# A change to a kernel

A Trainium2 kernel in raw Bass. Each change is traced through the code before it is run; then its result is given, and at the end why.

## The inputs

From the reference program:

~~~python
D_MODEL = 1024
BATCH = 1
SEQ = 256
DEPTH = 2
N_A_LAYERS = DEPTH // 2
N_B_LAYERS = DEPTH - N_A_LAYERS
RET_HEADS = 4
RET_QK_DIM = D_MODEL // RET_HEADS
RET_V_DIM = 2 * RET_QK_DIM
RET_CHUNK = 128
RET_THETA = 10000.0
RET_IN_WIDTH = 2 * RET_HEADS * RET_QK_DIM + 2 * RET_HEADS * RET_V_DIM
DIFF_HEADS = 8
DIFF_HEAD_DIM = D_MODEL // (2 * DIFF_HEADS)
DIFF_V_DIM = 2 * DIFF_HEAD_DIM
ROPE_THETA = 500000.0
ROPE_DIM = DIFF_HEAD_DIM // 4
Q_BLOCK = 128
PEER_HEADS = 8
PEER_N_KEYS = 128
PEER_N_EXPERTS = PEER_N_KEYS * PEER_N_KEYS
PEER_KEY_DIM = 256
PEER_TOPK = 16
PEER_CHUNK = 128
DN_ALPHA = (2 * DEPTH) ** 0.25
DN_BETA = (8 * DEPTH) ** -0.25
LN_EPS = 1e-5
DEPTH_2 = 1
CHUNK = 64
D_A = D_MODEL // 2
N_A = 64
H_A = D_A // N_A
LORA_W = max(32, int(round(1.8 * D_A ** 0.5 / 32)) * 32)
LORA_A = max(32, int(round(1.8 * D_A ** 0.5 / 32)) * 32)
LORA_G = max(32, int(round(0.6 * D_A ** 0.8 / 32)) * 32)
LNX_EPS = 64e-5
D_B = D_MODEL // 2
HD_B = 64
def setup_inputs(seed=0):
    out = dict(first_inputs(seed))
    for name, value in second_inputs(seed + 1).items():
        if name != "x":
            out[name + "_2"] = value
    return out
def setup_inputs(seed=0):
    import zlib
    import numpy as np
    out = dict(_drawn_inputs(seed))
    spreads = {}
    factors = {'diff_subln_g': 6.605,
     'rwkv_w_up_2': 8.0,
     'rwkv_a0_2': 5.395,
     'rwkv_k_k_2': 4.751,
     'rwkv_k_a_2': 3.59,
     'rwkv_lnx_g_2': 4.011,
     'rwkv_lnx_b_2': 8.0,
     'fox_q_norm_2': 7.01,
     'fox_k_norm_2': 7.829,
     'ffn2_norm_2': 3.04}
    for name, (base, spread) in spreads.items():
        noise = np.random.default_rng([zlib.crc32(name.encode()), seed]).standard_normal(out[name].shape)
        drawn = base * np.exp(spread * noise) if base else spread * noise
        out[name] = __import__('jax').numpy.asarray(drawn.astype(out[name].dtype))
    for name, factor in factors.items():
        out[name] = (out[name] * factor).astype(out[name].dtype)
    return out
~~~

## The kernel

This version passes the check below. Parts that the changes do not touch are left out, as marked.

~~~python
import math
from contextlib import ExitStack
import numpy as np
import concourse.bass as bass
from concourse import mybir
F32 = mybir.dt.float32
U32 = mybir.dt.uint32
FR = mybir.dt.float32r
ALU = mybir.AluOpType
ACT = mybir.ActivationFunctionType
AX = mybir.AxisListType.X
T = 256
# ... lines 13 to 26 left out
GATE_TILE = 62
# ... lines 28 to 46 left out
def weight_tiles():
    out = []
    def add(name, idx, by="V"):
        out.append((name, idx, by))
    def peer(l):
        for i in range(16):
            add("peer_q", l * 16 + i, "V" if i else "P")
        for i in range(128):
            add("peer_u", l * 128 + i, "V" if i < 3 else "P")
# ... lines 56 to 96 left out
TILE = {(name, idx): i for i, (name, idx, _) in enumerate(TILES)}
# ... lines 98 to 102 left out
    def done(self, ins, *name):
        ins.then_inc(self.sem, 1)
        self.n += 1
        if name:
            self.value[name] = self.n
# ... lines 108 to 115 left out
def b3(ap, shape, at):
    return ap.unsqueeze(at).broadcast_to(shape)
def as32(ap):
    return ap.bitcast(F32)
def program(nc, A, out):
    ctx = ExitStack()
    with ctx:
        def sb(name, n):
            return ctx.enter_context(nc.sbuf_tensor(name, [128, n], F32))
        def sem(name):
            return ctx.enter_context(nc.semaphore(name))
        def both(name, n):
            at = -(-nc.sbuf_base // 32) * 32
            t = sb(name, n)
            return t, nc.alloc_sbuf_tensor_at(name + "_r", [128, n], FR, offset=at)
        def sbr(name, n):
            return ctx.enter_context(nc.sbuf_tensor(name, [128, n], FR))
        W, WF = both("W", 32768)
        ring, low_part = zip(*[both(f"ring{i}", UNIT) for i in range(NR)])
        hi = [sbr(f"hi{i}", UNIT) for i in range(NH)]
        xTt, xTr = both("xT", 4096)
        xt = sb("x", 2048)
        oht, ohr = both("oht", 2048)
        gbt = xTt[:, 0:2048]
        con = sb("con", NCON)
        col = sb("col", NCOL)
# ... lines 142 to 147 stand in the diff
        def C(name, w=None):
            return con[:, CON[name]:CON[name] + (w or CONW[name])]
        ident = C("ident")
        iota = C("iota")
        def pc(name, i=0, rows=slice(0, 128)):
            return col[rows, COLS[name] + i:COLS[name] + i + 1]
        def prow(r, n):
            return A["prow"][r:r + 1, 0:n].broadcast_to([128, n])
        class Area:
            def __init__(self, at=0):
                self.top = at
            def __call__(self, n, at=None):
                if at is not None:
                    self.top = at
                o = self.top
                self.top += n
                assert self.top <= 32768, self.top
                return W[:, o:o + n]
# ... lines 166 to 171 left out
        mm = Signal(sem("s_matmul"))
# ... lines 173 to 185 left out
        def at(signal, *name):
            return signal.sem, 0 if counting[0] else signal.value[name]
# ... lines 188 to 191 left out
        def loaded(name):
            return load_sem.get(name) or (s_out, 0)
        bank_of, held, before, emptied = {}, [None] * 8, {}, {}
        def ps(*name):
            return psum[bank_of[name]]
# ... lines 197 to 208 left out
        Wv = W[:, :].rearrange("p (a t) -> p a t", t=256)
# ... lines 210 to 218 left out
        P_keys = W[:, 0:2 * UNIT]
        sv3 = selT[:, :].rearrange("p (z t) -> p z t", z=3)
        P_oh = [oht[:, q * 1024:q * 1024 + 1024].rearrange("p (s z n) -> p s z n", s=4, z=2) for q in range(2)]
# ... lines 222 to 268 left out
        M_ar = W[:, 0:4096].rearrange("p (z u n) -> p u z n", z=2, u=16)
# ... lines 270 to 306 left out
            return z.rearrange("p (j t) -> p j t", j=2)
        def tok3(z, tt, c):
            return z[:, tt, c * 128:c * 128 + 128]
        def weave(parts):
            parts = list(parts)
            while parts:
                for q in list(parts):
                    if next(q, "end") == "end":
                        parts.remove(q)
        def diff_turn(nb, n):
            streams = ((1, 0, 0), (1, 1, 1), (0, 0, 2), (0, 1, 0))
            return [(tt, u, nb * 4 + u * 2 + m) for tt, u, o in streams for m in range(2) if o + 3 * m == n]
        def groups(k):
            return (k % 2 * 2, k % 2 * 2 + 1)
        def fox_turn(n):
            return [(n // 4, n % 4)] if 0 <= n < 8 else []
# ... lines 323 to 333 stand in the diff
                    pe.wait_ge(*emptied[before[name]])
                return psum[b]
            def parts(stage, src, nchunk, among=tuple(range(8)), first=0, ready=None):
                for c in range(first, nchunk, 2):
                    b = bank(stage, "T", c, among=among)
                    if ready is not None:
                        pe.wait_ge(*ready(c))
                    for j in range(2):
                        for tt in range(2):
                            ins = pe.transpose(b[:, j * 256 + tt * 128:j * 256 + tt * 128 + 128], src(tt, c + j), ident)
                    mm.done(ins, stage, "T", c)
            def mat_t(tiles, stage, *name, among=tuple(range(8)), first=False, behind=None):
                b = bank(*name, among=among)
                for j, i in enumerate(tiles):
                    n = NTH[i] % NH
                    o = b[:, j * 256:j * 256 + 256]
                    pe.wait_ge(*low(i))
                    for k in range(8):
                        if first and j == 0 and k % 2 == 0:
                            pe.wait_ge(*at(dve, stage, "Tl", k))
                        h, l = hi[n][:, k * 128:k * 128 + 128], low_part[i % NR][:, k * 128:k * 128 + 128]
                        pe.matmul(o, h, xT[:, k, 0:256], start=k == 0, stop=False)
                        pe.matmul(o, h, xT[:, k, 256:512], start=False, stop=False)
                        ins = pe.matmul(o, l, xT[:, k, 0:256], start=False, stop=k == 7)
                    mm.done(ins, "eaten", i)
                    if j == 1:
# ... lines 360 to 367 stand in the diff
                    if first and k % 2 == 0:
                        pe.wait_ge(*at(dve, stage, "Tl", k))
                    h, l = hi[n][:, k * 128:k * 128 + 128], low_part[i % NR][:, k * 128:k * 128 + 128]
                    pe.matmul(b, h, xT[:, k, :], start=k == 0, stop=k == 7, skip_group_check=True)
                    ins = pe.matmul(b[:, 0:256], l, xT[:, k, 0:256], start=False, stop=k == 7, skip_group_check=True)
                mm.done(ins, "eaten", i)
                mm.also(*name)
            def mat_n(tiles, stage, *name, among=tuple(range(8)), first=False):
                bs = [bank(*name, tt, among=among) for tt in range(2)]
                for q, i in enumerate(tiles):
                    n = NTH[i] % NH
                    pe.wait_ge(*low(i))
                    if first:
                        pe.wait_ge(*at(dve, stage, "Tl", 2 * q))
                    for k in range(2):
                        for tt in range(2):
# ... lines 384 to 394 left out
            def row_part(b, v, i, q, first, last):
# ... lines 396 to 398 left out
                pe.matmul(b, ah, h, start=first, stop=False)
# ... lines 400 to 404 left out
            def mat_out_steps(name, tiles, lhs, ready, among=tuple(range(8)), ahead=None, fine=False):
                bs = [bank(name, k, among=among) for k in range(4)]
# ... lines 407 to 435 left out
            def retention():
# ... lines 437 to 439 left out
                for h in range(4):
                    for z in range(2):
                        mat_t([TILE["ret_qk", (h * 2 + z) * 2 + j] for j in range(2)], "x0", "ret_qk", h, z, first=h + z == 0)
# ... lines 443 to 447 left out
                    b = bank("ret_s", h)
# ... lines 449 to 457 left out
                    ys = [bank("ret_y", h, tt) for tt in range(2)]
# ... lines 459 to 469 left out
            def peer(l):
                parts(("peer", l), lambda tt, c: tok3(x, tt, c), 8, ready=lambda c: at(dve, "norm", l, 0, 3 if c else 2))
                for i in range(16):
                    mat_w(TILE["peer_q", l * 16 + i], ("peer", l), "peer_q", l, i, first=i == 0)
                B7 = tuple(range(7))
                mm.done(pe.matmul(bank("peer_iota", l, among=(7,))[:, 0:128], ident, iota, start=True, stop=True), "peer_iota", l)
                pe.wait_ge(*at(dve, "peer_q", l, 15))
                pe.wait_ge(s_keys, 32 * (l + 1))
                for tt in range(2):
                    for g in range(4):
                        b = bank("peer_s", l, tt, g, among=B7)
                        for j in range(4):
                            hp = g * 4 + j
                            o = (hp % 8) * 128
                            ins = pe.matmul(b[:, j * 128:j * 128 + 128], P_qT[:, hp, tt * 128:tt * 128 + 128],
                                            P_keys[:, hp // 8 * UNIT + o:hp // 8 * UNIT + o + 128], start=True, stop=True)
# ... lines 486 to 492 stand in the diff
                    mm.done(ins, "peer_g", l, g)
                for i in range(0, 128, 2):
                    for tt in range(2):
                        if i == PICK_TILE[tt]:
                            b = bank("peer_pick", l, tt, among=B7)
                            pe.wait_ge(*at(dve, "picks", l, tt))
# ... lines 499 to 507 stand in the diff
                HI4, LO4 = (4, 5, 6, 7), (0, 1, 2, 3)
                parts("diff", lambda tt, c: tok3(x, tt, c), 8, ready=lambda c: at(dve, "norm", 0, 1, 3 if c else 2))
                def group(z, nb):
                    yield from mat_n([TILE[D_names[z], nb * 4 + j] for j in range(4)], "diff", "diff_p", z, nb,
                                     first=z + nb == 0, among=HI4)
                def turned(z, nb):
                    name = ("diff_q", "diff_k")[z]
                    pe.wait_ge(*at(dve, "diff_rope", z, nb))
                    parts(name, lambda tt, c: tok3(D_nat[z], tt, c), nb * 4 + 4, among=LO4, first=nb * 4)
                def scores(tt, u, h):
                    own = (tt * 2 + u,)
                    kw = 128 * (tt + 1)
                    b = bank("diff_s", tt, h, among=own)
                    ins = pe.matmul(b[:, 0:kw], D_qT[0:64, h, tt * 128:tt * 128 + 128], D_kT[0:64, h, 0:kw], start=True, stop=True)
                    mm.done(ins, "diff_s0", tt, h)
# ... lines 523 to 526 left out
                def weights(tt, u, h):
                    a2 = D_hd[tt, u][2]
                    b = bank("diff_t", tt, h, among=(tt * 2 + u,))
# ... lines 530 to 533 left out
                def outputs(tt, u, h):
                    aT = D_hd[tt, u][3]
                    ob = bank("diff_o", tt, h, among=(tt * 2 + u,))
# ... lines 537 to 554 left out
                def out_ahead(k):
                    if k == 4:
                        pe.wait_ge(*at(dve, "diff_norm", 1))
                        parts("diff_oT", lambda tt, c: tok3(D_o, tt, c), 8, among=LO4, first=4)
# ... lines 559 to 587 left out
            def ffn(n):
                parts(("ffn", n), lambda tt, c: tok3(F_xs, tt, c), 8, ready=lambda c: at(dve, "rms", ("ffn", n), 1, c // 4))
                for i in range(44):
                    mat_w(TILE[f"f{n}_13", i], ("ffn", n), "ffn", n, i, first=i == 0)
                mat_out(("ffn_out", n), [TILE[f"f{n}_2", i] for i in range(22)], lambda k: F_hid[:, k, :],
                        lambda k: [at(dve, "hidden", n, k)])
            def mixer():
                parts("mix", lambda tt, c: tok3(M_xs, tt, c), 8, ready=lambda c: at(dve, "rms", "mix", 1, c // 4))
                RW, FX, LATE = (0, 1, 2, 3), (4, 5, 6, 7), (4, 5, 6, 7)
                def prod(name, lhs, rhs, g):
                    b = bank(*name, among=RW)
# ... lines 599 to 601 left out
                def shift(i):
                    mat_t([TILE["in_shift", 2 * SHIFT[i] + j] for j in range(2)], "mix", "shift", i, among=RW, first=i == 0)
                def head_sums(name, src):
                    for c in range(0, 4, 2):
                        b = bank(name, c, among=FX)
# ... lines 607 to 616 left out
                for c in range(0, 4, 2):
                    for name, wt, rows, chunk in (("w_up", M_upt, slice(0, 32), 12), ("a_up", M_upt, slice(32, 64), 12),
                                                  ("g_up", M_gpt, slice(0, 96), 13)):
                        b = bank(name, c, among=FX if c else RW)
# ... lines 621 to 627 left out
                b = bank("kk2", among=FX)
# ... lines 629 to 634 left out
                for c in range(0, 4, 2):
                    b = bank("kk_all", c, among=FX)
# ... lines 637 to 646 left out
                b = bank("fox_f", among=FX)
# ... lines 648 to 655 left out
                def chunk_values():
                    for g in range(2):
                        b = bank("Vs", g, among=RW)
# ... lines 659 to 661 left out
                def products(g):
                    for name, l in (("LB", M_bBD), ("X0", None), ("MK", M_kBD)):
                        if l is None:
                            prod((name, g), lambda i: M_aBD[:, i, :], lambda i: M_bBD[:, i, :], g)
                            continue
                        for half in range(2):
                            b = bank(name, g, half, among=RW)
# ... lines 669 to 673 left out
                def half_step(k):
# ... lines 675 to 678 left out
                    if k < 8:
                        z, g = k // 4, k % 4
                        b = bank("bdT", z, g, among=RW)
# ... lines 682 to 691 left out
                def scores(tt, hp):
                    kw = 128 * (tt + 1)
                    b = bank("fox_s", tt, hp, among=(6,))
                    for m_ in range(2):
# ... lines 696 to 702 left out
                        ins = pe.matmul(ov, row.broadcast_to([8, 128]), M_fz[1][:, 0:kw], start=False, stop=True)
                        mm.done(ins, "fox_s" if m_ else "fox_s0", tt, hp)
                def weights(tt, hp):
                    b = bank("fox_t", tt, hp, among=RW)
# ... lines 707 to 712 left out
                def outputs(tt, hp):
                    if hp == 0:
                        bank("fox_o", tt, among=(7,))
# ... lines 716 to 767 left out
                for n in range(4):
                    S = M_S[n % 2]
                    b = bank("R", n, among=RW)
# ... lines 771 to 780 left out
                    b = bank("SA", n, among=RW)
# ... lines 782 to 787 left out
                    if n < 3:
                        b = bank("dS", n, among=RW)
# ... lines 790 to 796 left out
                    b = bank("Y", n, among=RW)
# ... lines 798 to 807 left out
                    if n:
                        last = bank("yT", n - 1, among=RW)
# ... lines 810 to 813 left out
                bs = [bank("rw_out", q, among=RW) for q in range(2)]
# ... lines 815 to 823 left out
                bs += [bank("rw_out", q, among=RW) for q in range(2, 4)]
# ... lines 825 to 836 left out
                def mixed(nh):
                    pe.wait_ge(*at(dve, "mixed", nh))
                    parts("mixT", lambda tt, c: tok3(M_ga, tt, c), nh * 4 + 4, among=LATE, first=nh * 4)
# ... lines 840 to 850 left out
        def scalar_program(a):
            todo = [0]
            def step(*args, name=(), **kw):
                a.wait_ge(act.sem, act.n)
                act.done(a.activation(*args, **kw), *name)
            def split(i):
                while todo[0] < len(SPLIT) and SPLIT[todo[0]] <= i:
# ... lines 858 to 861 left out
                    hid.done(a.activation(hi[m % NH][:, :], ring[j % NR][:, :], ACT.Copy), j)
                    todo[0] += 1
            def parts(stage, nchunk, dst, gain=None, first=0):
                for c in range(first, nchunk, 2):
                    pv = j2(ps(stage, "T", c))
                    a.wait_ge(*at(mm, stage, "T", c))
                    if gain is None:
                        act.done(a.activation(dst[:, c:c + 2, 0:256], pv, ACT.Copy), stage, "Th", c)
                    else:
                        for j in range(2):
                            act.done(a.activation(dst[:, c + j, 0:256], pv[:, j, :], ACT.Identity, scale=gain(c + j)),
                                     stage, "Th", c)
            def natural(stage, nchunk, dst, first=0):
                for c in range(first + 2, nchunk, 4):
                    a.wait_ge(*at(mm, stage, "T", c))
                    act.done(a.activation(dst[:, c:c + 2, :], j2(ps(stage, "T", c)), ACT.Copy), stage, "Tn", c)
# ... lines 878 to 884 left out
            def retention():
                parts("x0", 8, xT)
                for h in range(4):
# ... lines 888 to 894 left out
                    for tt in range(2):
                        a.wait_ge(*at(mm, "ret_v", h))
                        act.done(a.activation(R_v[tt], ps("ret_v", h, tt), ACT.Copy), "ret_v", h, tt)
# ... lines 898 to 902 left out
                        if h:
                            a.wait_ge(*at(dve, "ret_yn", h - 1))
                        act.done(a.activation(R_sg[tt], ps("ret_g", h, tt), ACT.Silu), "ret_g", h, tt)
                        empties(act, "ret_g", h, tt)
                for i in range(16):
                    split(TILE["ret_out", i] + 2)
                    if i == 3:
                        parts(("ret", 3), 4, R_ygT[:, 12:16, :])
            def peer(l):
                parts(("peer", l), 8, xT)
                for i in range(16):
                    split(TILE["peer_q", l * 16 + i] + 2)
                for tt in range(2):
                    for g in range(4):
                        a.wait_ge(*at(mm, "peer_s", l, tt, g))
# ... lines 918 to 933 stand in the diff
                exps = {EXP_TILE[tt]: tt for tt in range(2)}
                for i in range(128):
                    if i in exps:
# ... lines 937 to 944 stand in the diff
                        n = (t1 - t0) * 2
                        act.done(a.activation(W[:, t0 * 256:t1 * 256].rearrange("p (n i) -> p n i", n=n), b3(iota, [128, n, 128], 1),
# ... lines 947 to 953 stand in the diff
                    split(TILE["peer_v", l * 128 + k] + 2)
            def softmax(name, s, p, kw, mx, ss):
                a.wait_ge(*at(dve, "max", *name))
                for m in range(2):
                    act.done(a.activation(p[:, m, 0:kw], s[:, m, 0:kw], ACT.Exp, bias=mx[:, m:m + 1], scale=0.125,
                                          accum_out=ss[:, m:m + 1]), "exp", *name)
            def diff():
                parts("diff", 8, xT)
                a.wait_ge(*at(dve, "lam_in"))
                act.done(a.activation(D_ls[:, 2:4], D_ls[:, 0:2], ACT.Exp), "lam")
                def group(z, nb):
                    for j in range(4):
                        split(TILE[D_names[z], nb * 4 + j] + 2)
                        if j < 3:
                            yield
                    for tt in range(2):
                        a.wait_ge(*at(mm, "diff_p", z, nb))
                        act.done(a.activation(D_nat[z][:, tt, nb * 512:nb * 512 + 512], ps("diff_p", z, nb, tt), ACT.Copy),
                                 "diff_p", z, nb, tt)
                        empties(act, "diff_p", z, nb, tt)
                def weights(tt, u, h):
                    kw = 128 * (tt + 1)
                    a.wait_ge(*at(mm, "diff_t", tt, h))
                    act.done(a.activation(D_hd[tt, u][3][:, 0:kw], ps("diff_t", tt, h)[:, 0:kw], ACT.Copy), "diff_aT", tt, h)
# ... lines 978 to 981 left out
                def outputs(tt, u, h):
# ... lines 983 to 985 left out
                    act.done(a.activation(D_o[:, tt, h * 128:h * 128 + 128], o, ACT.Copy))
# ... lines 987 to 1009 left out
                natural("diff_q", 8, D_qT, first=4)
                next(values)
                natural("diff_k", 8, D_kT, first=4)
# ... lines 1013 to 1021 left out
                parts("diff_oT", 8, D_oT, lambda c: pc("dsub"), first=4)
                for i in range(4, 8):
                    split(TILE["diff_out", i] + 2)
            def ffn(n, after):
# ... lines 1026 to 1028 left out
                def cut(i):
                    a.wait_ge(*at(dve, "gated_h", n, i))
                    act.done(a.activation(F_hid[:, i, 0:256], F_t2[i % 2], ACT.Copy), "hidden", n, i)
# ... lines 1032 to 1041 left out
            def mixer():
# ... lines 1043 to 1047 left out
                def shifted(i):
# ... lines 1049 to 1051 left out
                    for j in range(2):
                        act.done(a.activation(M_P[:, p0 + j, :], ps("shift", i)[:, j * 256:j * 256 + 256], ACT.Identity,
                                              scale=pc("omu", p0 + j)), "shift", i)
                def fox_tile(i):
                    split(TILE["in_fox", i] + 2)
                def fox_out(z):
                    for tt in range(2):
                        a.wait_ge(*at(mm, "fox_p", z))
                        act.done(a.activation(M_fnat[z][:, tt, :], ps("fox_p", z, tt), ACT.Copy), "fox_p", z, tt)
# ... lines 1061 to 1066 left out
                def block_diagonal(i, src, *name, **kw):
                    for h in range(2):
                        act.done(a.activation(M_BD[i][h * 64:h * 64 + 64, :, h * 64:h * 64 + 64], u16(src, h), ACT.Copy, **kw), *name)
# ... lines 1070 to 1081 left out
                for c in range(0, 4, 2):
# ... lines 1083 to 1089 left out
                    act.done(a.activation(c4(M_gT)[:, c:c + 2, :], j2(ps("g_up", c)), ACT.Copy), "g_up", c)
                    empties(act, "g_up", c)
                a.wait_ge(act.sem, act.n)
                for c in range(4):
                    act.done(a.activation(c4(M_tmp)[:, c, :], c4(M_av)[:, c, :], ACT.Identity, scale=pc("ka", c), bias=pc("oka", c)), "ka")
# ... lines 1095 to 1098 left out
                for c in range(4):
                    act.done(a.activation(c4(M_kn)[:, c, :], M_P[:, 4 + c, :], ACT.Square, scale=pc("kk", c)), "kk_sq")
# ... lines 1101 to 1104 left out
                act.done(a.activation(M_eP, M_eP, ACT.Exp, scale=DECAY), "decay_p")
# ... lines 1106 to 1110 left out
                act.done(a.activation(M_eL, M_Lc, ACT.Exp, scale=DECAY), "decay_l")
                shift_tile(5, 1)
                act.done(a.activation(M_eN, M_Lc, ACT.Exp, scale=-DECAY), "decay_n")
# ... lines 1114 to 1126 left out
                block_diagonal(0, M_eP, scale=-1.0)
# ... lines 1128 to 1144 left out
                step(M_fz[1], M_fz[1], ACT.Exp, scale=-1.0)
                step(M_fz[1], M_fz[1], ACT.Ln, bias=1.0, name=("fox_ln",))
                for name, dst, gain in (("fox_q", M_fqT, "fq"), ("fox_k", M_fkT, "fk")):
                    a.wait_ge(*at(mm, name, "T", 2))
                    act.done(a.activation(dst[:, 2:4, :], j2(ps(name, "T", 2)), ACT.Copy, scale=pc(gain)), name, "Tn", 2)
                    empties(act, name, "T", 2)
                def half_step(k):
                    lev = k // 2
                    for g in groups(k):
                        a.wait_ge(*at(mm, "T1", lev, g))
                        act.done(a.activation(h2(M_T1, g), ps("T1", lev, g), ACT.Copy), "T1", lev, g)
                        empties(act, "T1", lev, g)
                    if k < 8:
                        z, g = k // 4, k % 4
                        a.wait_ge(*at(mm, "bdT", z, g))
                        act.done(a.activation((M_bBD, M_kBD)[z][:, g * 4:g * 4 + 4, :].rearrange("p u n -> p (u n)"), ps("bdT", z, g),
                                              ACT.Copy), "bdT", z, g)
                        empties(act, "bdT", z, g)
                def weights(tt, hp):
                    kw = 128 * (tt + 1)
                    a.wait_ge(*at(mm, "fox_t", tt, hp))
                    act.done(a.activation(M_oaT[:, :, 0:kw], ps("fox_t", tt, hp).rearrange("p (m k) -> p m k", m=2)[:, :, 0:kw],
                                          ACT.Copy), "fox_aT", tt, hp)
# ... lines 1168 to 1184 left out
                def whole(n):
                    t = slice(n * 64, n * 64 + 64)
                    a.wait_ge(*at(dve, "y", n))
                    act.done(a.activation(M_yP[:, :, t], c4(M_yT)[:, :, t], ACT.Copy), "yP", n)
                tiles = gate_tiles()
                for g in range(2):
                    a.wait_ge(*at(mm, "Vs", g))
                    act.done(a.activation(M_Vs[:, g * 512:g * 512 + 512], ps("Vs", g), ACT.Copy), "Vs", g)
                    empties(act, "Vs", g)
                o = M_o.rearrange("p (a d) -> p a d", a=2)
                for n in range(ROUNDS):
# ... lines 1196 to 1202 left out
                    for tt, hp in fox_turn(n - 4):
                        if hp == 3:
                            a.wait_ge(*at(mm, "fox_av", tt, hp))
                            act.done(a.activation(o[:, tt, :], ps("fox_o", tt), ACT.Copy), "fox_o", tt)
# ... lines 1207 to 1211 left out
                for n in range(4):
                    a.wait_ge(*at(mm, "R", n))
                    act.done(a.activation(M_R.rearrange("p c v -> p (c v)"), ps("R", n)[:, 0:256], ACT.Copy), "R", n)
# ... lines 1215 to 1220 left out
                    act.done(a.activation(M_SA.rearrange("p c v -> p (c v)"), ps("SA", n)[:, 0:256], ACT.Copy), "SA", n)
                    empties(act, "SA", n)
                    a.wait_ge(*at(mm, "Y", n))
                    act.done(a.activation(Yv[:, :, n, :], ps("Y", n)[:, 0:256].rearrange("p (c v) -> p c v", c=4), ACT.Copy), "Y", n)
# ... lines 1225 to 1231 left out
                for i in range(7):
                    split(TILE["w_out", i] + 2)
                    if i == 1:
                        parts("mixT", 8, M_mT, first=4)
# ... lines 1236 to 1243 left out
        def vector_program(v):
            todo = [0]
            def step(fn, *args, name=()):
                if dve.n:
                    v.wait_ge(dve.sem, dve.n)
                dve.done(fn(*args), *name)
# ... lines 1250 to 1258 left out
            def halves(out, *name, done=()):
                b = ps(*name)
                v.wait_ge(*at(mm, *name))
                red_(out, b.rearrange("p (z t) -> p t z", z=2), ALU.add, name=done)
                empties(dve, *name)
            def red_(out, a, op, name=()):
                step(v.tensor_reduce, out, a, AX, op, name=name)
# ... lines 1266 to 1272 left out
            def parts(stage, nchunk, dst, gain=None, first=0):
                for c in range(first, nchunk, 2):
# ... lines 1275 to 1283 left out
            def natural(stage, nchunk, dst, first=0):
                for c in range(first, nchunk, 4):
# ... lines 1286 to 1288 left out
            def rsqrt(outp, inp, scale, eps, *name):
                ts_(outp, inp, scale, eps, ALU.mult, ALU.add, name=("var", *name))
# ... lines 1291 to 1383 left out
            def topk(l):
                def picked(tt):
                    v.wait_ge(*at(mm, "peer_pick", l, tt))
                    b = ps("peer_pick", l, tt)
                    step(v.tensor_copy, sv3[:, :, tt * 128:tt * 128 + 128], b[:, 0:384].rearrange("p (z t) -> p z t", z=3),
                         name=("picked", l, tt))
                    empties(dve, "peer_pick", l, tt)
                for tt in range(2):
# ... lines 1392 to 1408 left out
                    tt_(cd, b3(sv[:, :, 0, :], [128, 8, 16, 16], 3), b3(sv[:, :, 1, :], [128, 8, 16, 16], 2), ALU.add)
# ... lines 1410 to 1419 left out
                    tt_(e3, tv, tv[:, :, 0:1].broadcast_to([128, 8, 16]), ALU.subtract, name=("gate_in", l, tt))
                    for z in range(2):
# ... lines 1422 to 1427 left out
                        tt_(eq, b3(P_jf[z], [128, 128, 16], 2), b3(iota[:, 0:16], [128, 128, 16], 1), ALU.is_equal)
                        eh = P_cand.rearrange("p (h k j) -> p h k j", h=8, k=16)
                        tt_(eh, eh, b3(iv[:, :, z, :], [128, 8, 16, 16], 2), ALU.mult)
                        red_(P_picks[tt][z], eq, ALU.add)
                    v.wait_ge(*at(act, "gate_exp", l, tt))
                    red_(P_ssum, e3, ALU.add)
                    step(v.reciprocal, P_rinv, P_ssum)
                    tt_(P_picks[tt][2].rearrange("p (h k) -> p h k", h=8), e3, b3(P_rinv, [128, 8, 16], 2), ALU.mult,
                        name=("picks", l, tt))
                picked(1)
            def peer(l):
                parts(("peer", l), 8, xT)
                for i in range(16):
                    split(TILE["peer_q", l * 16 + i] + 2)
                    if i:
                        halves(P_qT[:, i - 1, :], "peer_q", l, i - 1, done=("peer_q", l, i - 1))
                halves(P_qT[:, 15, :], "peer_q", l, 15, done=("peer_q", l, 15))
                split(TILE["peer_u", l * 128 + 2])
                topk(l)
                io = ps("peer_iota", l)[:, 0:128]
                def one_hots(g):
                    hot = P_oh[g % 2]
                    if g < 2:
                        v.wait_ge(*at(dve, "picked", l, 1))
# ... lines 1452 to 1467 stand in the diff
                    hi_part = P_prep[:, k % 4, :]
                    dve.done(v.tensor_tensor(hi_part[:, 256:512], Wv[:, k, :], as32(hi_part[:, 0:256]), ALU.subtract), "prep", l, k)
                one_hots(0)
                one_hots(1)
                step(v.memset, W[:, P_ONES[-1][1] * 256:], 1.0)
                v.wait_ge(*at(act, "ones", l))
                v.wait_ge(*at(act, "gelu", l, GATE_TILE - 2))
                for g in range(64):
                    wg = Wv[:, :, g * 4:g * 4 + 4]
                    v.wait_ge(*at(mm, "peer_g", l, g))
                    step(v.tensor_tensor, wg, wg, ps("peer_g", l, g).rearrange("p (s a) -> p a s", s=4), ALU.mult, name=("gated", l, g))
# ... lines 1479 to 1491 stand in the diff
                    split(TILE["peer_v", l * 128 + k] + 2)
                if l == 0:
                    layer_norm(("peer_v", l), l, 1)
                    split(TILE["diff_q", 1])
                else:
                    layer_norm(("peer_v", l), l, 1, between=lambda: mean_square(("ffn", 1), 0))
                    scaled(("ffn", 1), F_xs, 0)
                    mean_square(("ffn", 1), 1)
                    scaled(("ffn", 1), F_xs, 1)
            def softmax_in(name, pt, s, kw, mask, mx):
                v.wait_ge(*at(mm, *name))
                tt_(s[:, :, 0:kw], pt.rearrange("p (m k) -> p m k", m=2)[:, :, 0:kw], b3(mask, [128, 2, kw], 1), ALU.add)
                empties(dve, *name)
                red_(mx, s[:, :, 0:kw], ALU.max)
            def diff():
# ... lines 1507 to 1511 left out
                red_(D_ls[:, 0:2], lp, ALU.add, name=("lam_in",))
# ... lines 1513 to 1520 left out
                dcos, dsin = (C(t).rearrange("p (a d) -> p a d", a=2).unsqueeze(2).broadcast_to([128, 2, 8, 8]) for t in ("dcos", "dsin"))
# ... lines 1522 to 1553 left out
                def norm(nb):
                    v.wait_ge(*at(act, "diff_o", nb))
                    rsqrt(D_rr[nb], D_rr[nb], 1.0 / 128, LN_EPS, "diff", nb)
                    for tt in range(2):
                        ov = D_o[:, tt, nb * 512:nb * 512 + 512].rearrange("p (h d) -> p h d", h=4)
                        stt_(ov, ov, 1.0 - LAM_INIT, b3(D_rr[nb][:, tt * 4:tt * 4 + 4], [128, 4, 128], 2), ALU.mult, ALU.mult,
# ... lines 1560 to 1580 left out
                natural("diff_q", 8, D_qT, first=4)
                natural("diff_k", 8, D_kT, first=4)
# ... lines 1583 to 1594 left out
                parts("diff_oT", 8, D_oT, lambda c: pc("dsub"), first=4)
# ... lines 1596 to 1618 left out
            def mixer():
# ... lines 1620 to 1622 left out
                step(v.tensor_copy, M_heads.rearrange("p (h d) -> p h d", h=8), b3(ident[0:8, 0:8], [8, 8, 64], 2), name=("heads",))
# ... lines 1624 to 1629 left out
                def mm4(m):
                    return b3(m, [128, 4, 128], 1)
                def mask(m):
                    return M_mkp[:, 128 + m * 64:192 + m * 64]
                def mm8(m):
                    return b3(mask(m), [128, 8, 64], 1)
# ... lines 1636 to 1639 left out
                def mm42(m):
                    return mask(m).unsqueeze(1).unsqueeze(1).broadcast_to([128, 4, 2, 64])
# ... lines 1642 to 1654 left out
                def fox_sums(z):
                    for tt in range(2):
                        i = z * 2 + tt
                        v.wait_ge(*at(act, "fox_sq", i))
                        red_(M_rr[:, i * 8:i * 8 + 8], M_fsq[i % 3].rearrange("p (h d) -> p h d", h=8), ALU.add, name=("fox_sum", i))
                    rr = M_rr[:, z * 16:z * 16 + 16]
                    ts_(rr, rr, 1.0 / 64, RMS_EPS, ALU.mult, ALU.add, name=("var", "fox", z))
                def fox_scaled(z):
                    v.wait_ge(*at(pool, "rsqrt", "fox", z))
                    for tt in range(2):
                        nv = M_fnat[z][:, tt, :].rearrange("p (h d) -> p h d", h=8)
                        rr = M_rr[:, (z * 2 + tt) * 8:(z * 2 + tt) * 8 + 8]
                        tt_(nv, nv, b3(rr, [128, 8, 64], 2), ALU.mult, name=("fox_qk", z, tt))
# ... lines 1668 to 1745 left out
                ones = C("bdones")[0:8, 0:1].broadcast_to([8, 256])
# ... lines 1747 to 1751 left out
                def products(g):
                    def masked(name, dst):
                        for half in range(2):
                            o = (g * 4 + half * 2) * 256
                            v.wait_ge(*at(mm, name, g, half))
                            tt_(dst[:, o:o + 512].rearrange("p (u n) -> p u n", u=2), ps(name, g, half).rearrange("p (u n) -> p u n", u=2),
                                b3(M_mkp[:, 0:256], [128, 2, 256], 1), ALU.mult, name=("tri", g))
# ... lines 1759 to 1788 left out
                def weights(tt, hp):
# ... lines 1790 to 1792 left out
                    tt_(M_os[:, :, 0:kw], M_op[:, :, 0:kw], b3(M_oss[:, 2:4], [128, 2, kw], 2), ALU.mult, name=("fox_a", tt, hp))
# ... lines 1794 to 1821 left out
                def centre(n):
# ... lines 1823 to 1825 left out
                    red_(mu, y, ALU.add)
                    ts_(mu, mu, 1.0 / 64, None, ALU.mult)
                    tt_(y, y, b3(mu, [128, 4, 64], 2), ALU.subtract)
                    tt_(sq, y, y, ALU.mult)
                    red_(va, sq, ALU.add)
                    ts_(va, va, 1.0 / 64, LNX_EPS, ALU.mult, ALU.add, name=("var", "lnx", n))
                def spread(n):
# ... lines 1833 to 1835 left out
                    for h in range(2):
                        q = slice(h * 64, h * 64 + 64)
                        bd = M_aBD[q, :, h * 64:h * 64 + 64].rearrange("p (c n) v -> p n c v", n=4)[:, n]
                        tt_(bd, y[q], b3(va[q], [64, 4, 64], 2), ALU.mult, name=("yn", n))
# ... lines 1840 to 1853 left out
                for n in range(4):
# ... lines 1855 to 1857 left out
                    if n < 3:
                        S, S_next = M_S[n % 2], M_S[(n + 1) % 2]
                        bv = ps("dS", n)[:, 0:256].rearrange("p (c v) -> p c v", c=4)
                        dv = b3(decay[:, n], [128, 4, 64], 2)
# ... lines 1862 to 1902 left out
                for i in range(7):
                    split(TILE["w_out", i] + 2)
                    if i == 1:
                        parts("mixT", 8, M_mT, first=4)
# ... lines 1907 to 1926 left out
        def gpsimd_program(p):
            todo = [0]
            def load(name, pairs, first=()):
                if name not in load_sem:
                    load_sem[name] = (sem(f"s_load{len(load_sem)}"), 16 * len(pairs))
                for w in first:
# ... lines 1933 to 1935 left out
            def gains(l, i, *after):
                r = (l * 2 + i) * 2
                load(("gb", l, i), [(gbt[:, 0:1024], prow(r, 1024)), (gbt[:, 1024:2048], prow(r + 1, 1024))], [at(*after)])
            def split(i):
                while todo[0] < len(SPLIT) and SPLIT[todo[0]] <= i:
                    m, j = todo[0], SPLIT[todo[0]]
                    if TILES[j][2] == "P":
                        p.wait_ge(*at(hid, j))
                        lo_p.done(p.tensor_tensor(low_part[j % NR][:, :], ring[j % NR][:, :], as32(hi[m % NH][:, :]), ALU.subtract), j)
                    todo[0] += 1
            def power(v, *name):
                mh = C("mhalf", 1)
                shape = list(v.shape)
                p.wait_ge(*at(dve, "var", *name))
                pool.done(p.tensor_tensor(v, v, mh.broadcast_to(shape) if len(shape) == 2 else b3(mh, shape, 1), ALU.pow),
                          "rsqrt", *name)
            def roots(*name):
                for tt in range(2):
                    power(rs_r[:, tt:tt + 1], *name, tt)
# ... lines 1955 to 1961 stand in the diff
            load("first", [(con[:, n:], A["con"][:, n:]), (col[:, :], A["pcol"])])
            load("tables", [(tabs, A["rtab"])])
            p.wait_ge(*loaded("first"))
            for h in range(4):
                power(R_rr, "ret", h)
            gains(0, 0, act, "ret_g", 3, 1)
            split(TILE["peer_q", 0])
            roots("ln", 0, 0)
            peer(0)
            load("diff", [(D_lamt, prow(9, 256))], [at(dve, "norm", 0, 1)])
            power(D_rr[0], "diff", 0)
            gains(1, 0, mm, "diff_p", 2, 1)
            power(D_rr[1], "diff", 1)
            split(TILE["peer_q", 16])
            roots("ln", 1, 0)
# ... lines 1977 to 2091 left out
def layout(v):
# ... lines 2093 to 2122 left out
    for name, key in (("w0", "rwkv_w0_2"), ("a0", "rwkv_a0_2"), ("kk", "rwkv_k_k_2"), ("ka", "rwkv_k_a_2"),
                      ("rk", "rwkv_r_k_2"), ("lg", "rwkv_lnx_g_2"), ("lb", "rwkv_lnx_b_2")):
        pc(name, v[key])
    pcol[0:8, COLS["fb"]] = v["fox_f_bias_2"][0]
    pc("dsub", v["diff_subln_g"][0])
    for name, key in (("fq", "fox_q_norm_2"), ("fk", "fox_k_norm_2")):
        pc(name, np.tile(v[key][0], 2))
# ... lines 2130 to 2141 left out
    return {
# ... lines 2143 to 2145 left out
        "peer_k": v["peer_subkeys"].reshape(2, 2, 8, 128, 128).transpose(0, 1, 4, 2, 3).reshape(4, 128, UNIT),
        "peer_u": np.concatenate([tiles_t(v["peer_u"][l].T)
                                  for l in range(2)]),
        "peer_v": np.concatenate([tiles_o(v["peer_v"][l]) for l in range(2)]),
        "kv_k": tiles_n(v["kv_w"][:, :1024]), "kv_v": tiles_n(v["kv_w"][:, 1024:]),
        "diff_q": tiles_n(v["diff_w_q"][0]), "diff_out": tiles_o(v["diff_w_out"][0]),
        "f1_13": w13(v["ffn1_w1_2"][0], v["ffn1_w3_2"][0]), "f1_2": tiles_o(v["ffn1_w2_2"][0]),
        "f2_13": w13(v["ffn2_w1_2"][0], v["ffn2_w3_2"][0]), "f2_2": tiles_o(v["ffn2_w2_2"][0]),
        "in_shift": shift, "in_fox": tiles_n(fox[:, :1536]),
        "in_f": fox[:, 1536:].reshape(8, 128, 8).transpose(1, 0, 2).reshape(128, 64),
        "in_ga": tiles_n(win[:, 3240:4264]), "in_gb": tiles_n(win[:, 4264:5288]),
        "wup": np.concatenate([v["rwkv_w_up_2"][0], v["rwkv_a_up_2"][0]]), "gup": v["rwkv_g_up_2"][0],
        "selr": selr.reshape(8, 2048),
        "rw_out": tiles_o(v["rwkv_proj_2"][0]), "fx_out": tiles_o(v["fox_proj_2"][0]), "w_out": tiles_o(v["w_out_2"][0]),
    }
def kernel(**inputs):
# ... lines 2162 to 2168 stand in the diff
    program(nc, aps, out)
    r = _run(nc, [{f"in_{k}": a for k, a in arrays.items()}], core_ids=[0])
    return r.results[0]["out_0"].reshape(1, T, DM)
~~~

## The check

Each version is built for the chip and then run in the instruction-level simulator with its race detector on. The run must end, and the outputs must be finite and agree with the reference within bounds. A version can fail by a data race, a semaphore race, a deadlock, NaN or inf, wrong values, a read of memory that it has not written, or a refusal by the build. The simulator fills memory that was never written with NaN and refuses most reads of bytes that still belong to an earlier tile. The race detector takes semaphore waits and drains, with what follows from them, as order. Queue order serves between TensorE's matmuls and transposes, except in the row-tile case below; on another engine it does not order a compute instruction's write after an earlier compute instruction's read, whatever the distance. It also counts as data races, when nothing orders them, two engines on one PSUM bank and 32-partition quadrant, reads included; two matmuls from different row tiles of one tiling mode into one bank and quadrant; and two Pool instructions in which different Q7 cores both read or both write the same 16 partitions, the cores being counted from each operand's start partition. A wait on an engine's compute instruction covers its earlier compute instructions. Most reads of SBUF or PSUM bytes last written under another tensor's name are refused, padding included.

## Change 1, to the kernel above

~~~diff
--- before.py
+++ after.py
@@ -142,6 +142,7 @@
         sm = sb("small", 128)[:, :]
         selT = sb("selT", 768)
         fzt = sb("fzt", 256)
+        u_sum = [sb(f"usum{i}", 256)[:, :] for i in range(2)]
         xT = xTr[:, :].rearrange("p (c t) -> p c t", c=8)
         x = xt[:, :].rearrange("p (a d) -> p a d", a=2)
         psum = [ctx.enter_context(nc.psum_tensor(f"ps{i}", [128, 512], F32))[:, :] for i in range(8)]
@@ -323,11 +324,10 @@
         EXP_TILE, PICK_TILE = (25, 53), (32, 60)
         P_ONES = [(GATE_TILE + 8 * j, min(GATE_TILE + 8 * j + 8, PEER_A0 + 40)) for j in range(6)]
         def tensor_program(pe):
-            turn = {}
+            taken = [-1] * 8
             def bank(*name, among=tuple(range(8))):
-                k = turn.get(among, 0)
-                turn[among] = k + 1
-                b = among[k % len(among)]
+                b = min(among, key=lambda k: taken[k])
+                taken[b] = max(taken) + 1
                 bank_of[name], before[name] = b, held[b]
                 held[b] = name
                 if before[name] is not None and not counting[0]:
@@ -360,8 +360,8 @@
                         mm.also(*name)
                     if behind is not None:
                         behind(j)
-            def mat_w(i, stage, *name, first=False):
-                b = bank(*name)
+            def mat_w(i, stage, *name, first=False, among=tuple(range(8))):
+                b = bank(*name, among=among)
                 n = NTH[i] % NH
                 pe.wait_ge(*low(i))
                 for k in range(8):
@@ -486,7 +486,7 @@
                         mm.done(ins, "peer_s", l, tt, g)
                 def gate(g):
                     b = bank("peer_g", l, g, among=B7)
-                    pe.wait_ge(*at(dve, "hot", l, g))
+                    pe.wait_ge(*at(act, "hot", l, g))
                     for s in range(4):
                         hot = P_oh[g % 2]
                         ins = pe.matmul(b[:, s * 128:s * 128 + 128], hot[:, s, 1, :], hot[:, s, 0, :], start=True, stop=True)
@@ -499,9 +499,13 @@
                             for z in range(3):
                                 ins = pe.transpose(b[:, z * 128:z * 128 + 128], P_picks[tt][z], ident)
                             mm.done(ins, "peer_pick", l, tt)
-                    g = i - GATE_TILE
-                    mat_t([TILE["peer_u", l * 128 + i + j] for j in range(2)], None, "peer_u", l, i, among=B7,
-                          behind=(lambda j: gate(g + j)) if 0 <= g < 64 else None)
+                    if i < GATE_TILE:
+                        mat_t([TILE["peer_u", l * 128 + i + j] for j in range(2)], None, "peer_u", l, i, among=B7)
+                        continue
+                    for j in range(i, i + 2):
+                        mat_w(TILE["peer_u", l * 128 + j], None, "peer_u", l, j, among=B7)
+                        if j - GATE_TILE < 64:
+                            gate(j - GATE_TILE)
                 mat_out(("peer_v", l), [TILE["peer_v", l * 128 + i] for i in range(128)], lambda k: P_prep[:, k % 4, :],
                         lambda k: [at(dve, "prep", l, k)])
             def diff():
@@ -918,16 +922,23 @@
                         act.done(a.activation(P_sc[tt][:, g * 512:g * 512 + 512], ps("peer_s", l, tt, g), ACT.Copy), "peer_s", l, tt, g)
                         empties(act, "peer_s", l, tt, g)
                 def gelu(i):
-                    a.wait_ge(*at(mm, "peer_u", l, i))
-                    b = ps("peer_u", l, i)
-                    act.done(a.activation(W[:, i * 256:i * 256 + 512] if i < GATE_TILE else b, b, ACT.Gelu_apprx_tanh), "gelu", l, i)
                     if i < GATE_TILE:
+                        a.wait_ge(*at(mm, "peer_u", l, i))
+                        act.done(a.activation(W[:, i * 256:i * 256 + 512], ps("peer_u", l, i), ACT.Gelu_apprx_tanh), "gelu", l, i)
                         empties(act, "peer_u", l, i)
+                        return
+                    a.wait_ge(*at(dve, "summed", l, i))
+                    act.done(a.activation(ps("peer_u", l, i)[:, 0:256], u_sum[i % 2], ACT.Gelu_apprx_tanh), "gelu", l, i)
+                def scaled_hots(g):
+                    a.wait_ge(*at(dve, "equal", l, g))
+                    for q in range(4):
+                        h, tk = P_oh[g % 2][:, q, 1, :], g * 4 + q
+                        act.done(a.activation(h, h, ACT.Copy, scale=sv3[:, 2, tk:tk + 1]), "hot", l, g)
                 def prep(k):
                     if k == 0:
                         a.wait_ge(*at(dve, "gated", l, 63))
-                    if k == 126:
-                        a.wait_ge(*at(dve, "gelu", l, 126))
+                    if k == 124:
+                        a.wait_ge(*at(dve, "gelu", l, 127))
                     if k >= 4:
                         a.wait_ge(*at(mm, "eaten", TILE["peer_v", l * 128 + k - 4]))
                     act.done(a.activation(P_prep[:, k % 4, 0:256], Wv[:, k, :], ACT.Copy), "prep", l, k)
@@ -937,8 +948,16 @@
                         a.wait_ge(*at(dve, "gate_in", l, exps[i]))
                         act.done(a.activation(P_ev, P_ev, ACT.Exp), "gate_exp", l, exps[i])
                     split(TILE["peer_u", l * 128 + i] + 2)
-                    if i % 2 == 0 and i:
-                        gelu(i - 2)
+                    if i == GATE_TILE:
+                        scaled_hots(0)
+                        scaled_hots(1)
+                    if i <= GATE_TILE:
+                        if i % 2 == 0 and i:
+                            gelu(i - 2)
+                    else:
+                        if i - GATE_TILE + 1 < 64:
+                            scaled_hots(i - GATE_TILE + 1)
+                        gelu(i - 1)
                     if 42 <= i < 54 and i % 2:
                         t0, t1 = P_ONES[(i - 43) // 2]
                         a.wait_ge(*at(dve, "sixteen", l, 1))
@@ -947,7 +966,7 @@
                                               ACT.Identity, bias=1.0, scale=0.0), "ones", l)
                 prep(0)
                 prep(1)
-                gelu(126)
+                gelu(127)
                 for k in range(128):
                     if k < 126:
                         prep(k + 2)
@@ -1452,16 +1471,19 @@
                         v.wait_ge(*at(mm, "peer_iota", l))
                     else:
                         v.wait_ge(*at(mm, "peer_g", l, g - 2))
-                    dve.done(v.tensor_tensor(hot[:, :, 0, :], b3(io, [128, 4, 128], 1),
-                                             b3(sv3[:, 0, g * 4:g * 4 + 4], [128, 4, 128], 2), ALU.is_equal))
-                    for s in range(4):
-                        tk = g * 4 + s
-                        dve.done(v.tensor_scalar(hot[:, s, 1, :], io, sv3[:, 1, tk:tk + 1], sv3[:, 2, tk:tk + 1],
-                                                 ALU.is_equal, ALU.mult), "hot", l, g)
+                    places = sv3[:, 0:2, g * 4:g * 4 + 4].rearrange("p z s -> p s z").unsqueeze(3).broadcast_to([128, 4, 2, 128])
+                    dve.done(v.tensor_tensor(hot, io.unsqueeze(1).unsqueeze(1).broadcast_to([128, 4, 2, 128]), places, ALU.is_equal),
+                             "equal", l, g)
+                def summed(i):
+                    b = ps("peer_u", l, i)
+                    v.wait_ge(*at(mm, "peer_u", l, i))
+                    if i - GATE_TILE > 1:
+                        v.wait_ge(*at(act, "gelu", l, i - 2))
+                    red_(u_sum[i % 2], b.rearrange("p (z t) -> p t z", z=2), ALU.add, name=("summed", l, i))
                 def weigh(i):
                     v.wait_ge(*at(act, "gelu", l, i))
-                    wi = W[:, i * 256:i * 256 + 512]
-                    step(v.tensor_tensor, wi, wi, ps("peer_u", l, i), ALU.mult, name=("gelu", l, i))
+                    wi = W[:, i * 256:i * 256 + 256]
+                    step(v.tensor_tensor, wi, wi, ps("peer_u", l, i)[:, 0:256], ALU.mult, name=("gelu", l, i))
                     empties(dve, "peer_u", l, i)
                 def prep(k):
                     v.wait_ge(*at(act, "prep", l, k))
@@ -1479,13 +1501,17 @@
                     empties(dve, "peer_g", l, g)
                     if g < 62:
                         one_hots(g + 2)
-                    if g % 2 == 0 and g:
-                        weigh(GATE_TILE + g - 2)
+                    summed(GATE_TILE + g)
+                    if g:
+                        weigh(GATE_TILE + g - 1)
                 empties(dve, "peer_iota", l)
+                weigh(125)
+                summed(126)
                 prep(0)
                 prep(1)
-                weigh(124)
                 weigh(126)
+                summed(127)
+                weigh(127)
                 for k in range(127):
                     if k < 126:
                         prep(k + 2)
@@ -1955,7 +1981,7 @@
             def peer(l):
                 for i in range(128):
                     split(TILE["peer_u", l * 128 + i] + 2)
-                gains(l, 1, mm, "peer_u", l, 126)
+                gains(l, 1, mm, "peer_u", l, 127)
                 split(TILE["peer_v", l * 128 + 127] + 1)
                 roots("ln", l, 1)
             n = CONW["ident"]
@@ -2162,7 +2188,7 @@
     import concourse.bacc as _bacc
     from concourse.bass_utils import run_bass_kernel_spmd as _run
     arrays = {k: np.ascontiguousarray(a) for k, a in layout({k: np.asarray(a) for k, a in inputs.items()}).items()}
-    nc = _bacc.Bacc("TRN2", target_bir_lowering=False, num_devices=1)
+    nc = _bacc.Bacc("TRN2", target_bir_lowering=False, num_devices=1, dynamic_dma_scratch_size=8192)
     aps = {k: nc.dram_tensor(f"in_{k}", a.shape, mybir.dt.from_np(a.dtype), kind="ExternalInput").ap()
            for k, a in arrays.items()}
     out = nc.dram_tensor("out_0", (T, DM), F32, kind="ExternalOutput").ap()
~~~

### Trace

1. The diff in its order.
- `u_sum`: two new SBUF tensors `usum0/1`, [128,256] F32, 2048 bytes per partition together.
- `bank`: the per-tuple turn counter is replaced by `taken`, choosing the least recently taken bank of `among`.
- `mat_w` gains `among`. `gate` waits for `hot` on act instead of dve.
- Peer_u tiles from 62 on use `mat_w`, one bank per tile, then `gate(j-62)`.
- Act: gelu for i>=62 reads `u_sum[i%2]` and writes PSUM columns 0:256. `scaled_hots` is added. Prep waits for `gelu 127` at k=124.
- DVE: one 4x2x128 compare per g, a new `summed`, `weigh` for one tile, and a new tail order.
- Pool: `gains` waits on `peer_u 127`. The DMA scratch is set to 8192.

2. Space. The growth is 2048 bytes per partition. The Trainium skill's SBUF page puts the usual DMA-descriptor scratch at 16 KiB, so 8192 gives back 8192 bytes, a net release of 6144. NR and NH are left out, so no total can be formed. The scratch serves the Pool queue, whose printed loads are few: tables, gains and the lambda rows. Whether they fit in half the ring is not settled by the printed lines.

3. Allocator, peer part. Once 62 is reached, B7 is taken cyclically: u(62+g) at position 2g, peer_g g at 2g+1. Position p waits for position p-7.
- Before position 0: u60 at -1, peer_pick 1 at -2, then u58, u56, u54, u52, u50. All are emptied by act `gelu` up to 60 or by `picked(1)`.
- `gate(3)`, position 7, waits for u62, emptied by `weigh(62)` in DVE trip g=1.
- In general u(62+g) waits for peer_g g-4, and gate g for u(59+g), weighed in trip g-2. Both lie behind PE work already issued.
- u126 (128) waits for g60. u127 (129) waits for u123, weighed in trip 62.
- `mat_out` takes the oldest: bank 7 (peer_iota), then g61, u124, g62. `empties(dve, "peer_iota", l)` stands after trip 63, and the last `one_hots(63)` is in trip 61. This closes.

4. Does the act/DVE/PE circle turn? At start DVE issues `one_hots(0)`, `one_hots(1)`, then waits for `gelu 60`. Act at i=62 does `scaled_hots(0)`, `scaled_hots(1)`, `gelu(60)`, so equal 0 and 1 are already issued.
- i=63: `scaled_hots(2)` needs equal 2, from DVE trip 0. That trip needs only peer_g 0, and PE needs hot 0. `gelu(62)` needs `summed(62)`, also trip 0.
- Trip g=30: DVE waits peer_g 30 (hot 30, act i=91), issues equal 32, `summed(92)`, then `weigh(91)`. The latter needs `gelu(91)` at act i=92, behind `scaled_hots(31)`, whose equal came in trip 29.
- Last: act i=124 does `scaled_hots(63)`. i=125 skips hots and does `gelu(124)`, which trip 63's `weigh(124)` needs.
No circle is found.

5. The tail. DVE: weigh 125, summed 126, prep 0, prep 1, weigh 126, summed 127, weigh 127. Act: i=126 `gelu(125)`, i=127 `gelu(126)` after summed 126, then prep 0, prep 1, `gelu(127)`. DVE prep 0 waits act prep 0, which waits gated 63. `gelu(127)` waits summed 127, which stands behind weigh 126, met by `gelu(126)`. It runs through. Act prep k up to 123 relies on gated 63, and `weigh(123)` is in trip 62 before it. k=124 waits for dve `gelu 127`, covering 124 to 127.

6. Could `u_sum` be overwritten under act? `summed(i)` waits `act gelu i-2` when i-62>1. For 64 that is gelu 62, the only earlier reader of the slot. In layer 1, 62 and 63 have no such wait, but DVE waited for gelu 126 and 127 through `weigh` in layer 0. The write goes through `red_`, under the same name, before act reads it. No unwritten read arises.

7. PSUM write by act. `gelu` writes 0:256 of the tile's bank after `summed` finished reading it. `weigh` reads after act, then empties. PE returns only after `emptied`. One engine holds the bank at a time. Types are F32, and `weigh` and the compare each have one PSUM tensor input.

8. One-hots. `hot` is [p,s,z,n]. `places` takes `sv3[:,0:2,g*4:g*4+4]` as p,s,z and broadcasts n, giving three free dims of 4, 2, 128. z=0 compares with row 0, z=1 with row 1, and act scales z=1 by `sv3[:,2,tk]`: the same product as before. ACT.Copy with a pointer scale already occurs in `scale=pc(gain)`. The overwrite by `one_hots(g+2)` waits peer_g g, and PE waited act hot g, so act's in-place write is ordered. `picked` was waited for by `one_hots(0)`, so act's read of `selT` follows. Layer 1's write to `selT` follows DVE's waits on act prep.

9. Is `oht` reused too soon as P_prep? The definition of P_prep is left out. If it is `ohr`, act prep 0 waits for gated 63, behind peer_g 63 and hot 63, so all users of `oht` have ended.

10. Values. `mat_w` forms h·xh and h·xl in the two halves and l·xh in the first. `summed` adds the halves before gelu, with start at k=0 clearing the bank's bits. The tile's W holds ones times gates, and the gelu factor commutes with later `gated` steps, since both are an in-place `ALU.mult`, ordered through `step`. `weigh(i)` covers exactly 256 columns. For i<62 `mat_t` is unchanged, and gelu 60 fills tiles 60 and 61 before gate 0 is applied.

11. `gains` overwrites `xTt[:,0:2048]` after mm `peer_u 127`, named by `mm.also(*name)`. It is the last tile to read xT.

12. Allocator elsewhere. A phase with one tuple keeps its cycle, shifted at most. Overlapping tuples (LO4 against single `tt*2+u`, FX against 6 and 7) may pair differently. The oldest taken bank is chosen, and each reuse still waits on `emptied[before[name]]`. Long-held banks are `fox_o` in (7,) and the output accumulators. The interleavings in diff and mixer are largely left out, so a changed predecessor that is emptied late cannot be excluded, though nothing printed shows one.

13. Weighing. No certain fault appears. The riskiest new access is act's gelu write into the peer_u bank, closed by `a.wait_ge(*at(dve, "summed", l, i))` and the `empties` in `weigh`. The residual risks are a deadlock from the new bank choice in the unprinted weaves, then space or the smaller scratch. The forecast is a pass.

Verdict before the run: it passes the check (chance of passing: 82 in 100).

### Result

The version passed the check. It also gave the right result on a Trainium2 chip.

## Why change 1 passed

A near version failed with a data race:

~~~text
RaceCondition: Single-core race (core 0)
WRITE(xT) without proper synchronization with prior op READ(xT_r_56) which is PE instruction #4133, but this WRITE is only synchronized with PE instructions through #4131. The current op is SDMA packets on SWDGE queue 0 (qPoolDynamic) engines 0,1,2,3,4,5,6,7,8,9,10,11,12,13,14,15 (#5 on engine 0).
Prior Instruction I-18514 :  PE Matmult out=[dt.float32@ps2_set:[[512, 128], [1, 256]]] in=[dt.float32r@xT_r_56_set:[[4096, 128], [1, 256]], dt.float32r@ring3_r_53_set:[[1024, 128], [1, 128]]] start_tensor_calc=False stop_tensor_calc=False tile_size=(128, 128) tile_position=(0, 0) 
[cut]
~~~

From that version to this one:

~~~diff
--- before.py
+++ after.py
@@ -1982,5 +1982,5 @@
                 for i in range(128):
                     split(TILE["peer_u", l * 128 + i] + 2)
-                gains(l, 1, mm, "peer_u", l, 126)
+                gains(l, 1, mm, "peer_u", l, 127)
                 split(TILE["peer_v", l * 128 + 127] + 1)
                 roots("ln", l, 1)
~~~

The easiest place to break is the early reuse of `xT`. `gains` loads the norm rows into `gbt = xTt[:, 0:2048]`, the bytes that `xTr` names for the matmuls. Its only printed guard against the readers is its wait on `mm`.

Before the change `mat_t` handled tiles in pairs, so the name `("peer_u", l, 126)` stood for tiles 126 and 127. From `GATE_TILE` on, `mat_w` signals each tile by itself, through `mm.done(ins, "eaten", i)` and `mm.also(*name)`. The value of 126 then ends before tile 127 reads `xT`. The line `gains(l, 1, mm, "peer_u", l, 127)` moves the wait to the last reader; the later `mat_out` takes `P_prep`.

The near version kept 126. Its message has the SWDGE write of `xT` ordered only through PE #4131, while #4133 reads `xT_r` with `ring3_r` into 256 columns. That form fits the low-part matmul of tile 127, `pe.matmul(b[:, 0:256], l, xT[:, k, 0:256], ...)`; the tile number is likely, since the message does not print it.

The deciding rule, that a wait on an engine's compute instruction covers it and that engine's earlier compute instructions but not its later ones, comes from the check's text and the message. The only difference between the two versions is this operand.

The trace in hindsight. Step 11 decided it: it names the `gains` overwrite, the signal of tile 127 and the absence of a later `xT` reader. Two phrases elsewhere did not hold, neither of them near the race. Step 12 says that a phase with one tuple keeps its cycle, "shifted at most", but `min(among, key=lambda k: taken[k])` takes the banks in the order in which they were last taken. After B7 has turned while bank 7 was held for `peer_iota`, or after interleaved tuples, the order over all eight banks can be another permutation, and only the period stays. Step 2 lists the printed Pool loads without `load("first", ...)`. The recount of the bank positions (u62 at 0, u126 at 128, u127 at 129) and of the 6144 net bytes agrees. The pass settles the space and scratch doubts of step 2 and, for the simulator's schedule, the left-out bank pairings of step 12. Steps 2, 9 and 12 rested partly on left-out lines: NR and NH, the definition of `P_prep`, and the diff and mixer interleavings. The chip result was right in its own run. Step 13 ranked the gelu write as riskiest, while the near version broke at the load that step 11 had closed.

To carry over. When a signal that covered a pair of tiles is split into one per tile, recheck every wait on the pair's name, especially a DMA that overwrites the shared operand, and move it to the last reader.
